# PSUM banks named one by one with a per-phase map; GLA scores and attention heads issued in pairs; attention output produced feature-major

A Trainium2 kernel in Tile, reviewed for correctness before it was run.

## The reference

~~~python
import jax, jax.numpy as jnp
from jax import lax
import numpy as np
D_MODEL = 1024
BATCH = 1
SEQ = 256
DEPTH = 2
GRID_W = 64
CTX_LEN = 256
EPS = 1e-6
N_MOD = 9
MIX_W = D_MODEL
POOL_W = MIX_W // 4
GLA_W = MIX_W // 4
ATT_W = MIX_W // 4
FNET_W = MIX_W - POOL_W - GLA_W - ATT_W
POOL_WINDOWS = (2, 4, 8, 16)
POOL_GW = POOL_W // len(POOL_WINDOWS)
GLA_HEADS = 4
GLA_DV = GLA_W // GLA_HEADS
GLA_DK = GLA_DV // 2
GLA_RANK = 16
GLA_TAU = 16.0
GLA_CHUNK = 64
ATT_HD = 64
ATT_QH = ATT_W // ATT_HD
ATT_KVH = 2
ATT_GROUP = ATT_QH // ATT_KVH
ROPE_FREQS = ATT_HD // 4
ROPE_THETA = 10000.0
Q_BLOCK = 128
FNET_HEADS = 4
FNET_HD = FNET_W // FNET_HEADS
D_FF = 2816
PROJ_SIZES = (POOL_W,
              GLA_HEADS * GLA_DK, GLA_HEADS * GLA_DK, GLA_W, GLA_RANK, GLA_RANK, GLA_W,
              ATT_QH * ATT_HD, ATT_KVH * ATT_HD, ATT_KVH * ATT_HD,
              FNET_W)
D_IN = sum(PROJ_SIZES)
kernel_name = 'hybrid_parallel_group_diffusion_block'
def rmsnorm(x, g):
    xf = x.astype(jnp.float32)
    y = xf * lax.rsqrt(jnp.mean(xf * xf, axis=-1, keepdims=True) + EPS)
    return (y * g.astype(jnp.float32)).astype(x.dtype)
def adaln(h, g, shift, scale):
    return rmsnorm(h, g) * (1 + scale) + shift
def swiglu(h, wg, wu, wd):
    return (jax.nn.silu(h @ wg) * (h @ wu)) @ wd
def half_ffn(h, g, m, wg, wu, wd):
    return h + 0.5 * m[2] * swiglu(adaln(h, g, m[0], m[1]), wg, wu, wd)
def split_proj(p):
    cuts = [int(v) for v in np.cumsum(PROJ_SIZES)[:-1]]
    return jnp.split(p, cuts, axis=-1)
def pool_mix(u, w_pool, s_pool):
    B, N, _ = u.shape
    uf = u.astype(jnp.float32)
    cs = jnp.concatenate([jnp.zeros((B, 1, POOL_W), jnp.float32), jnp.cumsum(uf, axis=1)], axis=1)
    t = jnp.arange(N)
    groups = []
    for gi, w in enumerate(POOL_WINDOWS):
        sl = slice(gi * POOL_GW, (gi + 1) * POOL_GW)
        lo = jnp.clip(t - w // 2, 0, N)
        hi = jnp.clip(t + w - w // 2, 0, N)
        cnt = (hi - lo).astype(jnp.float32)[None, :, None]
        csg = cs[:, :, sl]
        groups.append((csg[:, hi] - csg[:, lo]) / cnt - uf[:, :, sl])
    m = jnp.stack(groups, axis=2).astype(u.dtype)
    y = jnp.einsum('bngc,gcd->bngd', m, w_pool).reshape(B, N, POOL_W)
    return y * s_pool
def gla_scan(q, k, v, g, s0):
    B, H, N, _ = k.shape
    C = GLA_CHUNK
    nc = N // C
    with_out = q is not None
    def to_chunks(a):
        return jnp.moveaxis(a.reshape(B, H, nc, C, a.shape[-1]), 2, 0)
    mask = jnp.tril(jnp.ones((C, C), dtype=bool))
    def step(S, inp):
        if with_out:
            qi, ki, vi, gi = inp
        else:
            ki, vi, gi = inp
        b = jnp.cumsum(gi.astype(jnp.float32), axis=2)
        b_last = b[:, :, -1:, :]
        kf = ki.astype(jnp.float32)
        vf = vi.astype(jnp.float32)
        S_new = jnp.exp(b_last[:, :, 0, :, None]) * S + jnp.einsum('bhck,bhcv->bhkv', kf * jnp.exp(b_last - b), vf)
        if not with_out:
            return S_new, None
        qf = qi.astype(jnp.float32)
        o_inter = jnp.einsum('bhck,bhkv->bhcv', qf * jnp.exp(b), S)
        diff = b[:, :, :, None, :] - b[:, :, None, :, :]
        decay = jnp.exp(jnp.where(mask[:, :, None], diff, -jnp.inf))
        A = jnp.einsum('bhik,bhjk,bhijk->bhij', qf, kf, decay)
        return S_new, o_inter + jnp.einsum('bhij,bhjv->bhiv', A, vf)
    xs = (to_chunks(q), to_chunks(k), to_chunks(v), to_chunks(g)) if with_out else (to_chunks(k), to_chunks(v), to_chunks(g))
    S, o = lax.scan(step, s0, xs)
    if not with_out:
        return None, S
    return jnp.moveaxis(o, 0, 2).reshape(B, H, N, v.shape[-1]), S
def gla_prep(parts, wa, ba):
    q, k, v, rf, rb, og = parts
    B, N, _ = q.shape
    def hd(a, d):
        return a.reshape(B, N, GLA_HEADS, d).transpose(0, 2, 1, 3)
    def log_decay(r, w, b):
        return hd(jax.nn.log_sigmoid((r @ w + b).astype(jnp.float32)) / GLA_TAU, GLA_DK)
    return (hd(q, GLA_DK) * GLA_DK ** -0.5, hd(k, GLA_DK), hd(v, GLA_DV),
            log_decay(rf, wa[0], ba[0]), log_decay(rb, wa[1], ba[1]), og)
def gla_out(o, og, g):
    B, H, N, _ = o.shape
    o = rmsnorm(o, g).transpose(0, 2, 1, 3).reshape(B, N, GLA_W).astype(og.dtype)
    return o * jax.nn.silu(og)
def gla_mix(c_parts, l_parts, wa, ba, g_norm, ctx_out):
    qc, kc, vc, fc, bc, ogc = gla_prep(c_parts, wa, ba)
    ql, kl, vl, fl, bl, ogl = gla_prep(l_parts, wa, ba)
    B = ql.shape[0]
    s0 = jnp.zeros((B, GLA_HEADS, GLA_DK, GLA_DV), jnp.float32)
    rev = lambda a: jnp.flip(a, axis=2)
    oc_f, sc_f = gla_scan(qc if ctx_out else None, kc, vc, fc, s0)
    oc_b, sc_b = gla_scan(rev(qc) if ctx_out else None, rev(kc), rev(vc), rev(bc), s0)
    ol_f, _ = gla_scan(ql, kl, vl, fl, sc_f)
    ol_b, _ = gla_scan(rev(ql), rev(kl), rev(vl), rev(bl), sc_b)
    y_lat = gla_out(ol_f + rev(ol_b), ogl, g_norm)
    if not ctx_out:
        return None, y_lat
    return gla_out(oc_f + rev(oc_b), ogc, g_norm), y_lat
def rope_tables(n):
    rows = n // GRID_W
    row_id = jnp.repeat(jnp.arange(rows, dtype=jnp.float32), GRID_W)
    col_id = jnp.tile(jnp.arange(GRID_W, dtype=jnp.float32), rows)
    freqs = ROPE_THETA ** (-jnp.arange(ROPE_FREQS, dtype=jnp.float32) / ROPE_FREQS)
    ang = jnp.stack([row_id[:, None] * freqs, col_id[:, None] * freqs], axis=1)
    return jnp.cos(ang), jnp.sin(ang)
def rope_2d(x, cos, sin):
    B, N, H, _ = x.shape
    xr = x.astype(jnp.float32).reshape(B, N, H, 2, 2, ROPE_FREQS)
    x1, x2 = xr[..., 0, :], xr[..., 1, :]
    c = cos[None, :, None]
    s = sin[None, :, None]
    out = jnp.stack([x1 * c - x2 * s, x1 * s + x2 * c], axis=-2)
    return out.reshape(B, N, H, ATT_HD).astype(x.dtype)
def gqa_mix(qc, kc, vc, ql, kl, vl, q_g, k_g, cos, sin, ctx_out):
    B, L, _ = kc.shape
    N = ql.shape[1]
    scale = ATT_HD ** -0.5
    def heads(a, h):
        return a.reshape(a.shape[0], a.shape[1], h, ATT_HD)
    kc = rmsnorm(heads(kc, ATT_KVH), k_g)
    vc = heads(vc, ATT_KVH)
    kl = rope_2d(rmsnorm(heads(kl, ATT_KVH), k_g), cos, sin)
    vl = heads(vl, ATT_KVH)
    ql = rope_2d(rmsnorm(heads(ql, ATT_QH), q_g), cos, sin)
    keys = jnp.concatenate([kl, kc], axis=1)
    vals = jnp.concatenate([vl, vc], axis=1)
    nb = N // Q_BLOCK
    qb = ql.reshape(B, nb, Q_BLOCK, ATT_KVH, ATT_GROUP, ATT_HD).swapaxes(0, 1)
    def attend(q_blk):
        s = jnp.einsum('bqkgd,bskd->bkgqs', q_blk, keys).astype(jnp.float32) * scale
        p = jax.nn.softmax(s, axis=-1).astype(vals.dtype)
        return jnp.einsum('bkgqs,bskd->bqkgd', p, vals)
    ol = lax.map(attend, qb).swapaxes(0, 1).reshape(B, N, ATT_W)
    if not ctx_out:
        return None, ol
    qc5 = rmsnorm(heads(qc, ATT_QH), q_g).reshape(B, L, ATT_KVH, ATT_GROUP, ATT_HD)
    s = jnp.einsum('blkgd,bmkd->bkglm', qc5, kc).astype(jnp.float32) * scale
    p = jax.nn.softmax(s, axis=-1).astype(vc.dtype)
    oc = jnp.einsum('bkglm,bmkd->blkgd', p, vc).reshape(B, L, ATT_W)
    return oc, ol
def fnet_mix(u, w_f):
    B, N, _ = u.shape
    z = u.astype(jnp.float32).reshape(B, N, FNET_HEADS, FNET_HD).transpose(0, 2, 1, 3)
    f = jnp.fft.fft2(z, norm='ortho').real
    f = f.transpose(0, 2, 1, 3).reshape(B, N, FNET_W).astype(u.dtype)
    return f @ w_f
def token_mix(pc, pl, pool_w, pool_scale, gla_wa, gla_ba, gla_norm, q_g, k_g, fnet_w, cos, sin, ctx_out):
    cp = split_proj(pc)
    lp = split_proj(pl)
    gc, gl = gla_mix(cp[1:7], lp[1:7], gla_wa, gla_ba, gla_norm, ctx_out)
    ac, al = gqa_mix(cp[7], cp[8], cp[9], lp[7], lp[8], lp[9], q_g, k_g, cos, sin, ctx_out)
    y_lat = jnp.concatenate([pool_mix(lp[0], pool_w, pool_scale), gl, al, fnet_mix(lp[10], fnet_w)], axis=-1)
    if not ctx_out:
        return None, y_lat
    y_ctx = jnp.concatenate([pool_mix(cp[0], pool_w, pool_scale), gc, ac, fnet_mix(cp[10], fnet_w)], axis=-1)
    return y_ctx, y_lat
def setup_inputs(seed: int = 0) -> dict:
    key = jax.random.key(seed)
    ks = jax.random.split(key, 24)
    f32 = jnp.float32
    L, D = DEPTH, D_MODEL
    def nrm(k, shape, s):
        return jax.random.normal(k, shape, f32) * s
    return {
        'x': nrm(ks[0], (BATCH, SEQ, D), 1.0),
        'c': nrm(ks[1], (BATCH, D), 1.0),
        'ctx': nrm(ks[2], (BATCH, CTX_LEN, D), 1.0),
        'c_ctx': nrm(ks[3], (D,), 1.0),
        'w_mod': nrm(ks[4], (L, D, N_MOD * D), 0.5 * D ** -0.5),
        'b_mod': nrm(ks[5], (L, N_MOD * D), 0.01),
        'norm_g': 1.0 + nrm(ks[6], (L, 3, D), 0.02),
        'ffn_wg': nrm(ks[7], (L, 2, D, D_FF), D ** -0.5),
        'ffn_wu': nrm(ks[8], (L, 2, D, D_FF), D ** -0.5),
        'ffn_wd': nrm(ks[9], (L, 2, D_FF, D), D_FF ** -0.5),
        'w_in': nrm(ks[10], (L, D, D_IN), D ** -0.5),
        'w_out': nrm(ks[11], (L, MIX_W, D), MIX_W ** -0.5),
        'pool_w': nrm(ks[12], (L, len(POOL_WINDOWS), POOL_GW, POOL_GW), POOL_GW ** -0.5),
        'pool_scale': 1.0 + nrm(ks[13], (L, POOL_W), 0.1),
        'gla_wa': nrm(ks[14], (L, 2, GLA_RANK, GLA_HEADS * GLA_DK), GLA_RANK ** -0.5),
        'gla_ba': nrm(ks[15], (L, 2, GLA_HEADS * GLA_DK), 0.1),
        'gla_norm': 1.0 + nrm(ks[16], (L, GLA_DV), 0.02),
        'att_qnorm': 1.0 + nrm(ks[17], (L, ATT_HD), 0.02),
        'att_knorm': 1.0 + nrm(ks[18], (L, ATT_HD), 0.02),
        'fnet_w': nrm(ks[19], (L, FNET_W, FNET_W), FNET_W ** -0.5),
        'final_norm': 1.0 + nrm(ks[20], (D,), 0.02),
    }
def reference(x, c, ctx, c_ctx, w_mod, b_mod, norm_g, ffn_wg, ffn_wu, ffn_wd, w_in, w_out,
              pool_w, pool_scale, gla_wa, gla_ba, gla_norm, att_qnorm, att_knorm, fnet_w, final_norm):
    N = x.shape[1]
    cos, sin = rope_tables(N)
    xc = ctx
    for i in range(DEPTH):
        ctx_out = i < DEPTH - 1
        ml = jnp.split((jax.nn.silu(c) @ w_mod[i] + b_mod[i])[:, None, :], N_MOD, axis=-1)
        mc = jnp.split(jax.nn.silu(c_ctx) @ w_mod[i] + b_mod[i], N_MOD, axis=-1)
        x = half_ffn(x, norm_g[i, 0], ml[0:3], ffn_wg[i, 0], ffn_wu[i, 0], ffn_wd[i, 0])
        xc = half_ffn(xc, norm_g[i, 0], mc[0:3], ffn_wg[i, 0], ffn_wu[i, 0], ffn_wd[i, 0])
        pl = adaln(x, norm_g[i, 1], ml[3], ml[4]) @ w_in[i]
        pc = adaln(xc, norm_g[i, 1], mc[3], mc[4]) @ w_in[i]
        yc, yl = token_mix(pc, pl, pool_w[i], pool_scale[i], gla_wa[i], gla_ba[i], gla_norm[i],
                           att_qnorm[i], att_knorm[i], fnet_w[i], cos, sin, ctx_out)
        x = x + ml[5] * (yl @ w_out[i])
        x = half_ffn(x, norm_g[i, 2], ml[6:9], ffn_wg[i, 1], ffn_wu[i, 1], ffn_wd[i, 1])
        if ctx_out:
            xc = xc + mc[5] * (yc @ w_out[i])
            xc = half_ffn(xc, norm_g[i, 2], mc[6:9], ffn_wg[i, 1], ffn_wu[i, 1], ffn_wd[i, 1])
    return rmsnorm(x, final_norm)
_drawn_inputs = setup_inputs
def setup_inputs(seed=0):
    import zlib
    import numpy as np
    out = dict(_drawn_inputs(seed))
    spreads = {}
    factors = {'b_mod': 4.073,
     'norm_g': 5.725,
     'pool_scale': 2.929,
     'gla_ba': 8.0,
     'gla_norm': 8.0,
     'att_qnorm': 8.0,
     'att_knorm': 8.0,
     'final_norm': 2.955}
    for name, (base, spread) in spreads.items():
        noise = np.random.default_rng([zlib.crc32(name.encode()), seed]).standard_normal(out[name].shape)
        drawn = base * np.exp(spread * noise) if base else spread * noise
        out[name] = __import__('jax').numpy.asarray(drawn.astype(out[name].dtype))
    for name, factor in factors.items():
        out[name] = (out[name] * factor).astype(out[name].dtype)
    return out
~~~

## The kernel before

This version passed the check below.

Parts that the change does not touch are left out, as marked.

~~~python
from contextlib import ExitStack
import numpy as np
import concourse.bass as bass
import concourse.tile as tile
from concourse import mybir
from concourse._compat import with_exitstack
F32 = mybir.dt.float32
F32R = mybir.dt.float32r
U8 = mybir.dt.uint8
AF = mybir.ActivationFunctionType
ALU = mybir.AluOpType
AX = mybir.AxisListType
PSUM = bass.MemoryType.PSUM
P = 128
D = 1024
KB = D // P
NL = 256
T = 512
EPS = 1e-6
DFF = 2816
PARTS = ((0, 8), (8, 8), (16, 6))
LEVELS = (64, 32, 16, 8, 4, 2, 1)
CONST_COLS = (("trif", 128), ("trib", 128), ("strf", 128), ("strb", 128), ("hm", 256))
MIXC = sum(n for _, n in CONST_COLS)
def constants():
# ... lines 26 to 39 left out
    freqs = np.float32(10000.0) ** (-np.arange(16, dtype=np.float32) / np.float32(16))
    tok = np.arange(NL)
    ids = np.stack([(tok // 64).astype(np.float32), (tok % 64).astype(np.float32)], 0)
    d = np.arange(64)
# ... lines 44 to 46 left out
    rope = rope.transpose(2, 0, 1, 3).reshape(P, 256).astype(np.float32)
    n = np.arange(NL)
    an = 2 * np.pi * ((n[:, None] * n[None, :]) % NL) / NL
    sc = 1.0 / np.sqrt(256.0 * 64.0)
    dn = np.concatenate([np.cos(an[:, 0:129]) * sc, np.sin(an[:, 1:128]) * sc], axis=1)
    dn = dn.reshape(2, P, 256).transpose(1, 0, 2).reshape(P, 512)
    m = np.arange(64)
# ... lines 54 to 58 left out
    dft = np.concatenate([dn, dd.reshape(P, 256)], axis=1).astype(np.float32)
    inv = np.zeros((P, 2, NL))
    for blk in range(2):
        for hf in range(2):
            w = (2, 4, 8, 16)[2 * blk + hf]
            lo = np.clip(n - w // 2, 0, NL)
            hi = np.clip(n + w - w // 2, 0, NL)
            inv[64 * hf:64 * hf + 64, blk] = 1.0 / (hi - lo)
    inv = inv.reshape(P, 512).astype(np.float32)
    lm = np.zeros((P, len(LEVELS), P), np.float32)
    for k, s in enumerate(LEVELS):
        lm[:, k] = (p[:, None] // (2 * s) == p[None, :] // (2 * s)) & (p[:, None] // s != p[None, :] // s)
    return {"k_base": base, "k_mix": mix, "k_rope": rope, "k_dft": dft, "k_inv": inv,
            "k_lm": lm.reshape(P, -1)}
@with_exitstack
def backbone_kernel(ctx: ExitStack, tc: tile.TileContext, a: dict, out: bass.AP):
    nc = tc.nc
    V, A, TE, SY = nc.vector, nc.scalar, nc.tensor, nc.sync
    cpool = ctx.enter_context(tc.tile_pool(name="cpool", bufs=1))
    wpool = ctx.enter_context(tc.tile_pool(name="wpool", bufs=3))
    npool = ctx.enter_context(tc.tile_pool(name="npool", bufs=1))
    ps = ctx.enter_context(tc.tile_pool(name="ps", bufs=4, space=PSUM))
    uid = [0]
    def nm(s):
        uid[0] += 1
        return f"{s}_{uid[0]}"
    def bank(tag="mm", lab="b"):
        bufs = {"mm": 3, "pa": 2, "sc": 1, "pt": 1, "aux": 1}[tag]
        return ps.tile([P, 512], F32, tag=tag, name=nm(lab), bufs=bufs)
    GQ = nc.gpsimd
    base = cpool.tile([P, 6 * P], F32, name="base")
    ident = base[:, 0:P]
    sel = base[:, P:5 * P].rearrange("p (c q) -> p c q", c=4)
    ones = base[:, 5 * P:6 * P]
    A.dma_start(base[:, 0:P], a["k_base"][:, 0:P])
    mhalf = cpool.tile([P, 8], F32, name="mhalf")
    V.memset(mhalf, -0.5)
    oneb = cpool.tile([P, 1], F32, name="oneb")
    V.memset(oneb, 1.0)
    xT = cpool.tile([P, KB, T], F32, name="xT")
    modT = [cpool.tile([P, 9, KB, 2], F32, name=f"modT{l}") for l in range(2)]
    gsc = [cpool.tile([P, 3, KB, 2], F32, name=f"gsc{l}") for l in range(2)]
    gate = [cpool.tile([P, 2, KB, 2], F32, name=f"gate{l}") for l in range(2)]
    scc = cpool.tile([P, KB, 2], F32, name="scc")
    vt = [cpool.tile([P, P], F32, name=f"vt{i}") for i in range(2)]
    def conditioning(sp):
        crow = sp.tile([16, P], F32, name="crow")
        SY.dma_start(crow[0:8, :], a["c"].rearrange("o (r q) -> (o r) q", q=P))
        SY.dma_start(crow[8:16, :], a["c_ctx"].rearrange("(r q) -> r q", q=P))
        A.activation(scc[:, 0, 0:1], oneb, AF.Silu)
        pt = bank("aux", lab="pt")
        TE.transpose(pt[:, 0:16], crow, ident[0:16, 0:16])
        A.activation(scc, pt[:, 0:16].rearrange("p (v k) -> p k v", v=2), AF.Silu)
    def small_vectors(sp):
        vrow = [sp.tile([P, P], F32, name=f"vrow{l}") for l in range(2)]
# ... lines 114 to 122 left out
        for l in range(2):
            pt = bank(("sc", "aux")[l], lab="pt")
            TE.transpose(pt[:, 0:P], vrow[l], ident)
            V.tensor_copy(vt[l], pt[:, 0:P])
    def load_tokens(sp, tiles):
        n_ = 0
        ss = sp.tile([P, 4], F32, name="ss0")
        junk = sp.tile([P, D], F32, tag="mh", name="junk", bufs=3)
        for s, nmx in ((0, "x"), (1, "ctx")):
            for t in range(2):
                xr = tiles[:, 2 * s + t, :]
                SY.dma_start(xr, a[nmx][0, t * P:(t + 1) * P, :])
                A.activation(junk, xr, AF.Square, accum_out=ss[:, 2 * s + t:2 * s + t + 1])
                for hf in range(2):
                    pt = bank(("mm", "pa")[n_ % 2], lab="pt")
                    n_ += 1
                    for k in range(4):
                        TE.transpose(pt[:, k * P:(k + 1) * P], xr[:, (4 * hf + k) * P:(4 * hf + k + 1) * P], ident)
                    c0 = s * NL + t * P
                    V.tensor_copy(xT[:, 4 * hf:4 * hf + 4, c0:c0 + P],
                                  pt.rearrange("p (k q) -> p k q", k=4))
        return ss
    class First:
        def __init__(self, sp, raws):
            self.sp, self.raws = sp, raws
            self.cp = sp.tile([P, KB, P], F32R, name="cparts")
            V.memset(self.cp.bitcast(F32), 0.0)
            cv = self.cp[:, :, 0:4].rearrange("p k (v h) -> p k v h", h=2)
            A.copy(cv[:, :, :, 0], scc)
            V.tensor_tensor(cv[:, :, :, 1], scc, cv[:, :, :, 0].bitcast(F32), ALU.subtract)
        def load(self, kb):
            raw = self.raws[kb // 2 % 2][:, kb % 2]
# ... lines 155 to 158 left out
        def make(self, kb, raw):
# ... lines 160 to 162 left out
            for q in range(2):
                hi = self.sp.tile([P, 4, 256], F32R, tag="mh", name=nm("mh"), bufs=3)
                lo = self.sp.tile([P, 4, 256], F32R, tag="ml", name=nm("ml"), bufs=3)
# ... lines 166 to 171 left out
            mrow = self.sp.tile([4, 256], F32, tag="mrow", name=nm("mrow"), bufs=2)
# ... lines 173 to 176 left out
            msum = self.sp.tile([P, 2, 2], F32, tag="msum", name=nm("msum"), bufs=2)
# ... lines 178 to 186 left out
    nx = {"raw": 2, "hi": 2}
    def pick(tag, nb, own):
        if own is None:
            turn[tag] += 1
# ... lines 191 to 194 left out
    def rawtile(own=None):
        k = pick("raw", 2, own)
        return k.pop("pool").tile([P, 8, 256], F32, name=nm("raw"), **k)
    def wload(src, n, own=None, pin=False):
        raw = rawtile(own)
        ins = SY.dma_start(raw[:, 0:n, 0:src.shape[1]], src.rearrange("(k p) c -> p k c", p=P))
# ... lines 201 to 203 left out
    def wtiles(own=None):
        k = pick("hi", 3, own)
        pool, tag = k.pop("pool"), k.pop("tag")
        return (pool.tile([P, 8, P], F32R, tag=tag, name=nm("hi"), **k),
                pool.tile([P, 8, P], F32R, tag=tag + "l", name=nm("lo"), **k))
    def wsplit(raw, n, c0, own=None, pin=False):
        hi, lo = wtiles(own)
        i0 = A.copy(hi[:, 0:n, :], raw[:, 0:n, c0:c0 + P])
# ... lines 212 to 215 left out
        return hi, lo
    def ffn_raw(l, i, kind, f2, own=None, pin=False):
        w = a["ffn_wg" if kind == "g" else "ffn_wu"][l, i]
        return wload(w[:, f2 * 256:f2 * 256 + 256], KB, own, pin)
# ... lines 220 to 222 left out
    def mix_first(l):
# ... lines 224 to 229 left out
        return rw, [wsplit(raw_qk, KB, c, True) for c in (0, P)]
    def mm3(o, whl, ahl, kbs, n, tok0=0, first=True, last=True, k0=0):
        wh, wl = whl
        ah, al = ahl
# ... lines 234 to 249 left out
    class Mods:
        def __init__(self, pool, l, m0, m1):
            self.pool, self.l, self.m0, self.m1 = pool, l, m0, m1
            self.red = pool.tile([P, 9, 2, 32], F32, tag=f"red{m0}", name=nm("red"))
# ... lines 254 to 256 left out
        def _steps(self):
            l = self.l
            for m in range(self.m0, self.m1):
                nv = self.nvec(m)
                acc = [self.pool.tile([P, D], F32, tag=f"acc{v}", name=nm("acc")) for v in range(nv)]
                for kb in range(KB):
                    wm = self.pool.tile([P, D], F32, tag="wmb", name=nm("wmb"), bufs=2)
# ... lines 264 to 274 left out
                for v in range(nv):
                    tr = self.pool.tile([P, D], F32, tag="tr", name=nm("tr"))
# ... lines 277 to 294 left out
        def run(self, n=1):
# ... lines 296 to 298 left out
            return True
    def rsqrt(out, ps, tmp, scale):
        n = out.shape[-1]
        V.tensor_scalar(tmp, ps, scale, EPS, op0=ALU.mult, op1=ALU.add)
        nc.gpsimd.tensor_tensor(out, tmp, mhalf[:, 0:n], ALU.pow)
    class Stats:
        def __init__(self, S):
            self.S, self.n = S, len(S) * NL
            self.acc = npool.tile([P, T], F32, tag="ssacc", name=nm("ssacc"))
# ... lines 308 to 310 left out
        def add(self, kb, s=None):
# ... lines 312 to 315 left out
            if kb < KB - 1:
                sq = npool.tile([P, T], F32, tag="sq", name=nm("sq"))
# ... lines 318 to 320 left out
            if self.sq is None:
                self.sq = npool.tile([P, T], F32, tag="sqz", name=nm("sqz"))
            A.activation(self.sq[:, c], xT[:, kb, c], AF.Square)
        def fin(self, s, bc=True):
            pt = bank("sc", lab="ss")
            for k in range(2):
# ... lines 327 to 330 left out
        def spread(self, s, ss, bc=True, pb=None):
            ms = npool.tile([P, 2], F32, tag="ms", name=nm("ms"), bufs=2)
            rr = npool.tile([P, 2], F32, tag="rr", name=nm("rr"), bufs=2)
# ... lines 334 to 341 left out
    def adaln_kb(st, l, g, msh, xhl, s, kb):
        xh, xl = xhl
        c = slice(s * NL, (s + 1) * NL)
        tt = npool.tile([P, NL], F32, tag="tt", name=nm("tt"), bufs=3)
# ... lines 346 to 350 left out
    def xtiles():
        return tuple(npool.tile([P, KB, T], F32R, tag=x, name=nm(x)) for x in ("xh", "xl"))
# ... lines 353 to 358 left out
    def residual(o, m, gt, s):
        c = slice(s * NL, (s + 1) * NL)
        V.scalar_tensor_tensor(xT[:, m, c], o[:, c], gt[:, m, s:s + 1], xT[:, m, c], op0=ALU.mult, op1=ALU.add)
    def down(m_raw, nk, order, yhl, gt, S, new, bg=(), nxt=None, done=lambda m: None):
        n = len(S) * NL
        for mp in range(0, KB, 2):
# ... lines 365 to 383 left out
            for s in S:
# ... lines 385 to 389 left out
                new.fin(s, bc=new.bc)
    def group_kb(outs, ahl, kb, c, low=True):
        ah, al = ahl
        for o, (wh, wl) in outs:
# ... lines 394 to 401 left out
    def half_ffn(l, i, S, st, mods_at=None, done=None, nxt=None):
# ... lines 403 to 406 left out
        with tc.tile_pool(name=nm("ffn"), bufs=2) as fp:
# ... lines 408 to 410 left out
            if ahead:
                raws, first3 = ahead.pop()
            def chunk(kind, f, own=None):
                if (kind, f) in early:
                    return early.pop((kind, f))
# ... lines 416 to 421 left out
            def hidden():
                return (fp.tile([P, 8, T], F32R, tag="hh", name=nm("hh"), bufs=1),
                        fp.tile([P, 8, T], F32R, tag="hl", name=nm("hl"), bufs=1))
            if st is None:
                big = [fp.tile([P, 4 * D], F32, tag=x, name=nm("big"), bufs=1) for x in ("hh", "hl")]
                with tc.tile_pool(name="start", bufs=1) as sp:
# ... lines 428 to 475 left out
            mp_ = tc.tile_pool(name=nm("mods"), bufs=1)
            bga, bgb, flush = mods_at(mp_.__enter__()) if mods_at else ((), (), lambda: None)
            for f0, nf in PARTS:
                hh, hl = hidden()
                for j in range(nf):
# ... lines 481 to 488 left out
                    sg = fp.tile([P, T], F32, tag="sg", name=nm("sg"))
                    hf = fp.tile([P, T], F32, tag="hf", name=nm("hf"))
# ... lines 491 to 496 left out
                if f0 + nf == DFF // P:
                    new = Stats(S)
                    new.bc = done is None
                    flush()
                def rdn(mp, own):
                    return wload(a["ffn_wd"][l, i][f0 * P:(f0 + nf) * P, mp * P:(mp + 2) * P], nf, own)
                down(rdn, nf, range(nf), (hh, hl), gate[l][:, i], S, new, bgb, nxt, done or (lambda m: None))
# ... lines 504 to 507 left out
    def mixer(l, st):
        co = l == 0
        NQ = T if co else NL
        S = (0, 1) if co else (0,)
        TL = (0, 1, 2, 3) if co else (0, 1)
        NT = len(TL)
# ... lines 514 to 516 left out
        def pool_(name):
            return ms.enter_context(tc.tile_pool(name=nm(name), bufs=1))
        fp, pp, ap_, gp = pool_("fnet"), pool_("pool"), pool_("att"), pool_("gp")
        mix = gp.tile([P, MIXC], F32, name=nm("mix"))
# ... lines 521 to 525 left out
        lm = gp.tile([P, len(LEVELS) * P], U8, name=nm("lm"))
        lf = gp.tile([P, 2, T], F32, tag="E", name=nm("lf"), bufs=2)
# ... lines 528 to 530 left out
        rows = gp.tile([P, 3, 64], F32, name=nm("rows"))
        for k, nme in enumerate(("gla_norm", "att_qnorm", "att_knorm")):
            SY.dma_start(rows[:, k, :], a[nme][l][None, :].broadcast_to((P, 64)))
        rT = gp.tile([65, T], F32, tag="E", name=nm("rT"), bufs=2)
        waug = gp.tile([65, 256], F32, name=nm("waug"))
# ... lines 536 to 566 left out
        qk = gp.tile([P, 2, T], F32, name=nm("qk"))
# ... lines 568 to 584 left out
        for t2 in range(2):
# ... lines 586 to 589 left out
            e = gp.tile([P, 2, 256], F32, tag="AT", name=nm("e"), bufs=4)
# ... lines 591 to 598 left out
        bfb = gp.tile([P, 2, T], F32, name=nm("bfb"))
# ... lines 600 to 605 left out
        dec = gp.tile([P, 2, 4], F32, name=nm("dec"))
# ... lines 607 to 609 left out
        for t in range(4):
            TE.transpose(pk[:, t * P:(t + 1) * P], k_[:, t * P:(t + 1) * P], ident)
        ktm = gp.tile([P, 4, P], F32, tag="og", name=nm("ktm"))
        A.copy(ktm.rearrange("p t c -> p (t c)"), pk)
        ORD = ((2, 3, 0), (3, 2, 1))
        Sst = [[None] * 3 for _ in range(2)]
        kxs = []
        for d in range(2):
            psf = bank("pa", lab="psf")
            for k, t in enumerate(ORD[d]):
                TE.matmul(psf[:, k * P:(k + 1) * P], cm["strf" if d == 0 else "strb"], gtile(t, d),
                          start=True, stop=True)
            kx = gp.tile([P, 3, P], F32, tag="kx", name=nm("kx"), bufs=2)
            A.activation(kx.rearrange("p t c -> p (t c)"), psf[:, 0:3 * P], AF.Exp, scale=1.0 / 16)
            for k, t in enumerate(ORD[d]):
                V.tensor_tensor(kx[:, k], kx[:, k], ktm[:, t], ALU.mult)
            kxs.append(kx)
        v_ = gp.tile([P, 4, 256], F32, name=nm("v"))
        def states(d):
            for k, t in enumerate(ORD[d]):
                pu = bank(lab="pus")
                TE.matmul(pu[:, 0:256], kxs[d][:, k], v_[:, t, :], start=True, stop=True)
                sn = gp.tile([P, 256], F32, tag=f"S{d}{k}", name=nm("S"))
                V.tensor_tensor(sn, pu[:, 0:256], cm["hm"], ALU.mult)
# ... lines 634 to 636 left out
        rope = ap_.tile([P, 2, 2, 64], F32, name=nm("rope"))
        SY.dma_start(rope.rearrange("p a t d -> p (a t d)"), a["k_rope"])
        vK = ap_.tile([P, 4, P], F32, name=nm("vK"))
        xqk = ap_.tile([P, 4, 6, 64], F32, name=nm("xqk"))
        qkT = ap_.tile([P, 3, T], F32, name=nm("qkT"))
        msq = ap_.tile([P, 4, 2, 6], F32, name=nm("msq"))
        def prep(t, o, h0, nh):
            x = xqk[:, t, h0:h0 + nh]
            ov = o[:, 0:nh * 64].rearrange("p (h d) -> p h d", d=64)
            sq = ap_.tile([P, 4, 64], F32, tag="t1", name=nm("sq"), bufs=2)[:, 0:nh]
            if h0 == 0:
                A.copy(x.rearrange("p (b g) d -> p g b d", b=2), ov.rearrange("p (g b) d -> p g b d", b=2))
            else:
                A.copy(x, ov)
            A.activation(sq, x, AF.Square)
            m0, m1 = msq[:, t, 0, h0:h0 + nh], msq[:, t, 1, h0:h0 + nh]
            V.tensor_reduce(m0, sq, axis=AX.X, op=ALU.add)
            rsqrt(m1, m0, m0, 1.0 / 64)
            V.tensor_tensor(x, x, m1[:, :, None].broadcast_to((P, nh, 64)), ALU.mult)
            gr = rows[:, 1 if h0 == 0 else 2, None, :].broadcast_to((P, nh, 64))
            V.tensor_tensor(x, x, gr, ALU.mult)
            if t < 2:
                t1 = ap_.tile([P, 4, 64], F32, tag="t1", name=nm("t1"), bufs=2)[:, 0:nh]
# ... lines 660 to 667 left out
            nb = nh // 2
            pt = bank("pt", lab="ptq")
            for b in range(nb):
                TE.transpose(pt[:, b * P:(b + 1) * P],
                             x[:, 2 * b:2 * b + 2].rearrange("p h d -> p (h d)"), ident)
            A.copy(qkT[:, h0 // 2:h0 // 2 + nb, t * P:(t + 1) * P],
                   pt[:, 0:nb * P].rearrange("p (b q) -> p b q", q=P))
        def kv_cb(t, o):
            prep(t, o, 4, 2)
            A.copy(vK[:, t, :], o[:, P:256])
        AT = {}
        def scores(kt, qt, merge):
            for h in range(4):
                pa = bank("pa", lab="pa")
                hp = slice(32 * h, 32 * h + 32)
                for t in TL:
                    c = slice(t * P, (t + 1) * P)
                    TE.matmul(pa[:, c], kt[hp, c], qt[hp, c], start=True, stop=True, tile_position=(32 * h, 0))
                merge(h, pa)
                yield
        def level_operands(li):
            s = LEVELS[li]
            E = gp.tile([P, 2, T], F32, tag="E", name=nm("E"), bufs=2)
            qt, kt = E[:, 0], E[:, 1]
            def vw(x):
                return x[:, 0:NQ].rearrange("p (b h s) -> p b h s", h=2, s=s)
            nb = NQ // (2 * s)
            F, B, Q, K = vw(bf), vw(bb), vw(qt), vw(kt)
            fm = F[:, :, 0, s - 1:s].broadcast_to((P, nb, s))
            bm = B[:, :, 1, 0:1].broadcast_to((P, nb, s))
            V.tensor_tensor(Q[:, :, 1], F[:, :, 1], fm, ALU.subtract)
            V.tensor_tensor(Q[:, :, 0], B[:, :, 0], bm, ALU.subtract)
            if s > 1:
                V.tensor_tensor(K[:, :, 0], fm, F[:, :, 0], ALU.subtract)
                V.tensor_tensor(K[:, :, 1], bm, B[:, :, 1], ALU.subtract)
                A.activation(E[:, :, 0:NQ], E[:, :, 0:NQ], AF.Exp, scale=1.0 / 16)
                V.tensor_tensor(E[:, :, 0:NQ], E[:, :, 0:NQ], qk[:, :, 0:NQ], ALU.mult)
            else:
                A.activation(qt[:, 0:NQ], qt[:, 0:NQ], AF.Exp, scale=1.0 / 16)
                V.tensor_tensor(qt[:, 0:NQ], qt[:, 0:NQ], q_[:, 0:NQ], ALU.mult)
                kt = k_
            return kt, qt
        def levels():
            for h in range(4):
                AT[h] = gp.tile([P, 4, P], F32, tag="AT", name=nm("AT"), bufs=4)
            ops = level_operands(0)
            yield from scores(k_, q_, lambda h, pa: A.mul(AT[h][:, 0:NT].rearrange("p t q -> p (t q)"), pa[:, 0:NQ], 2.0))
            for li in range(len(LEVELS)):
                kt, qt = ops
                if li + 1 < len(LEVELS):
                    ops = level_operands(li + 1)
                mk = lm[:, li * P:(li + 1) * P][:, None, :].broadcast_to((P, NT, P))
                yield from scores(kt, qt, lambda h, pa, mk=mk: V.copy_predicated(
                    AT[h][:, 0:NT], mk, pa[:, 0:NQ].rearrange("p (t q) -> p t q", q=P)))
            yield from outputs()
        prev = {0: ((0, 1), (1, 2)), 1: ((0, 2), (1, 1)), 2: ((1, 0),), 3: ((0, 0),)}
        mg = gp.tile([P, 4, 2, 4], F32, name=nm("mg"))
        def outputs():
            qe = gp.tile([P, 2, T], F32, tag="E", name=nm("qe"), bufs=2)
# ... lines 727 to 730 left out
            for t in TL:
                c = slice(t * P, (t + 1) * P)
                po = bank("pa", lab="pog")
                for k, (d, si) in enumerate(prev[t]):
                    TE.matmul(po[:, 0:256], qe[:, d, c], Sst[d][si], start=(k == 0), stop=False)
                for h in range(4):
                    TE.matmul(po[:, h * 64:h * 64 + 64], AT[h][:, t, :], v_[:, t, h * 64:(h + 1) * 64],
                              start=False, stop=(h == 3))
                pov = po[:, 0:256].rearrange("p (h d) -> p h d", d=64)
                if t % 2:
                    sq = ap_.tile([P, 4, 64], F32, tag="t1", name=nm("sq"), bufs=2)
                else:
                    sq = gp.tile([P, 4, 64], F32, tag="kx", name=nm("sq"), bufs=2)
                A.activation(sq, pov, AF.Square)
                V.tensor_reduce(mg[:, t, 0], sq, axis=AX.X, op=ALU.add)
                rsqrt(mg[:, t, 1], mg[:, t, 0], mg[:, t, 0], 1.0 / 64)
                V.tensor_tensor(sq, pov, mg[:, t, 1, :, None].broadcast_to((P, 4, 64)), ALU.mult)
                V.tensor_tensor(sq, sq, og[:, t].rearrange("p (h d) -> p h d", d=64), ALU.mult)
                to_fm(sq.rearrange("p h d -> p (h d)"), 2, t)
                yield
        yatt = xqk[:, :, 0:4].rearrange("p t h d -> p t (h d)")
        def unit(t, h):
            k0, nk = (0, 4) if t < 2 else (2, 2)
            g, b = h // 2, h % 2
            hp = slice(64 * g, 64 * g + 64)
            nn = nk * P
            sc = bank("sc", lab="sc")
            TE.matmul(sc[:, 0:nn], qkT[hp, b, t * P:(t + 1) * P], qkT[hp, 2, k0 * P:T],
                      start=True, stop=True, tile_position=(64 * g, 0))
            mx = ap_.tile([P, 4], F32, tag="mx", name=nm("mx"), bufs=4)
            V.tensor_reduce(mx[:, 0:1], sc[:, 0:nn], axis=AX.X, op=ALU.max)
            V.tensor_scalar_mul(mx[:, 1:2], mx[:, 0:1], -0.125)
            pr = ap_.tile([P, T], F32, tag="pr", name=nm("pr"), bufs=3)
            A.activation(pr[:, 0:nn], sc[:, 0:nn], AF.Exp, bias=mx[:, 1:2], scale=0.125, accum_out=mx[:, 2:3])
            V.reciprocal(mx[:, 3:4], mx[:, 2:3])
            pt = bank("pt", lab="pt")
            for k in range(nk):
                TE.transpose(pt[:, k * P:(k + 1) * P], pr[:, k * P:(k + 1) * P], ident)
            pT = ap_.tile([P, T], F32, tag="pT", name=nm("pT"), bufs=2)
            A.copy(pT[:, 0:nn], pt[:, 0:nn])
            po = bank("aux", lab="pv")
            for k in range(nk):
                TE.matmul(po[:, 0:64], pT[:, k * P:(k + 1) * P], vK[:, k0 + k, 64 * g:64 * g + 64],
                          start=(k == 0), stop=(k == nk - 1))
            V.tensor_scalar_mul(yatt[:, t, h * 64:h * 64 + 64], po[:, 0:64], mx[:, 3:4])
        def run(g):
            for _ in g:
                pass
        def drive(*streams):
            st_ = [[0, n, g] for g, n in streams]
            while st_:
                e = min(st_, key=lambda e: (e[0] + 0.5) / e[1])
                e[0] += 1
                if next(e[2], "end") == "end":
                    st_.remove(e)
        run(proj_tm(wload(wi[:, 1312:1568], KB), kv_cb, range(4)))
        run(proj_tm(wload(wi[:, 1056:1312], KB), lambda t, o: prep(t, o, 0, 4), TL))
        later = []
        def att_units():
            for t in TL:
                for h in range(4):
                    unit(t, h)
                    if yhl and later:
                        k = later.pop(0)
                        to_fm(yatt[:, k], 4, k)
                    yield
                later.append(t)
        PADW = 272
        up = pp.tile([P, 2, 2, PADW], F32, name=nm("up"))
        u_ = fp.tile([P, 4, 256], F32, name=nm("u"))
        og_ = []
        def dense():
            yield from proj_tm(wload(wi[:, 512:768], KB), lambda t, o: A.copy(v_[:, t, :], o[:, 0:256]), range(4))
            for d in range(2):
                states(d)
                yield
            og = gp.tile([P, 4, 256], F32, tag="og", name=nm("og"))
            og_.append(og)
            yield from proj_tm(wload(wi[:, 800:1056], KB), lambda t, o: A.activation(og[:, t, :], o[:, 0:256], AF.Silu), TL)
            V.tensor_tensor(og[:, 0:NT].rearrange("p t (h d) -> p (t h) d", d=64),
                            og[:, 0:NT].rearrange("p t (h d) -> p (t h) d", d=64),
                            rows[:, 0, None, :].broadcast_to((P, 4 * NT, 64)), ALU.mult)
            yield from proj_tm(wload(wi[:, 1568:1824], KB), lambda t, o: A.copy(u_[:, t, :], o[:, 0:256]), TL)
            V.memset(up.rearrange("p a b c -> p (a b) c")[:, :, 0:8], 0.0)
            V.memset(up.rearrange("p a b c -> p (a b) c")[:, :, 264:272], 0.0)
            raw = wload(wi[:, 0:256], KB)
            for j in range(2):
                proj_fm(raw, j * P, lambda o, j=j: A.copy(up[:, j, 0:len(S), 8:264],
                                                          o[:, 0:NQ].rearrange("p (s c) -> p s c", c=NL)), n=NQ)
                yield
            yield from fnet()
            yield from pool()
        yhl = []
        def ysplit_tiles():
            if not yhl:
                yhl.extend(npool.tile([P, KB, T], F32R, tag=x, name=nm("y")) for x in ("xh", "xl"))
            return yhl
        def to_fm(src, blk0, t):
            yh, yl = ysplit_tiles()
            turn["y"] += 1
            pt = bank(("aux", "sc", "pt")[turn["y"] % 3], lab="pty")
            c = slice(t * P, (t + 1) * P)
            for j in range(2):
                TE.transpose(pt[:, j * P:(j + 1) * P], src[:, j * P:(j + 1) * P], ident)
            pv = pt[:, 0:256].rearrange("p (j q) -> p j q", j=2)
            A.copy(yh[:, blk0:blk0 + 2, c], pv)
            V.tensor_tensor(yl[:, blk0:blk0 + 2, c], pv, yh[:, blk0:blk0 + 2, c].bitcast(F32), ALU.subtract)
        def ysplit(blk, src, c=slice(0, NQ)):
            yh, yl = ysplit_tiles()
            A.copy(yh[:, blk, c], src)
            V.tensor_tensor(yl[:, blk, c], src, yh[:, blk, c].bitcast(F32), ALU.subtract)
        def pool():
            inv = pp.tile([P, 2, NL], F32, name=nm("inv"))
            SY.dma_start(inv.rearrange("p a c -> p (a c)"), a["k_inv"])
            pw = pp.tile([P, 2, P], F32, name=nm("pw"))
            V.memset(pw, 0.0)
            for g in range(4):
                hf = slice(64 * (g % 2), 64 * (g % 2) + 64)
                SY.dma_start(pw[hf, g // 2, hf], a["pool_w"][l, g])
            Z = slice(0, len(S))
            lo_, hi_, al_ = slice(0, 64), slice(64, P), slice(0, P)
            for j in range(2):
                sa = pp.tile([P, 2, PADW], F32, tag="sa", name=nm("sa"))
                sb = pp.tile([P, 2, PADW], F32, tag="sb", name=nm("sb"))
                def addsh(o, i, pr, r0, r1, d0, d1):
                    V.tensor_tensor(o[pr, Z, r0:r1], i[pr, Z, r0 + d0:r1 + d0], i[pr, Z, r0 + d1:r1 + d1], ALU.add)
                addsh(sa, up[:, j], al_, 1, 272, -1, 0)
                if j == 0:
                    addsh(sb, sa, hi_, 2, 271, -1, 1)
                else:
                    addsh(sb, sa, al_, 2, 271, -1, 1)
                    addsh(sa, sb, al_, 4, 269, -2, 2)
                    addsh(sb, sa, hi_, 8, 264, -4, 4)
                ml = pp.tile([P, 2, NL], F32, tag="ml", name=nm("ml"))
                iv = inv[:, j, None, :].broadcast_to((P, len(S), NL))
                for pr, src in ((lo_, sa), (hi_, sb)):
                    V.tensor_tensor(ml[pr, Z], src[pr, Z, 8:264], iv[pr], ALU.mult)
                V.tensor_tensor(ml[:, Z], ml[:, Z], up[:, j, Z, 8:264], ALU.subtract)
                py = bank(lab="pyp")
                TE.matmul(py[:, 0:NQ], pw[:, j, :], ml[:, Z].rearrange("p s c -> p (s c)"), start=True, stop=True)
                scl = vt[1][:, 96 + 2 * l + j:97 + 2 * l + j]
                yh, yl = yhl
                A.mul(yh[:, j, 0:NQ], py[:, 0:NQ], scl)
                V.scalar_tensor_tensor(yl[:, j, 0:NQ], py[:, 0:NQ], scl, yh[:, j, 0:NQ].bitcast(F32),
                                       op0=ALU.mult, op1=ALU.subtract)
                yield
        def fnet():
            dn = fp.tile([P, 2, 256], F32, name=nm("dn"))
            SY.dma_start(dn.rearrange("p t c -> p (t c)"), a["k_dft"][:, 0:512])
            df = fp.tile([P, 2, 512], F32, tag="ab", name=nm("df"))
# ... lines 881 to 884 left out
            wz = fp.tile([P, 2, 2, 256], F32, name=nm("wz"))
            for z in range(2):
                pw_ = bank(lab="pwz")
                for k in range(2):
                    TE.matmul(pw_[:, k * 256:(k + 1) * 256], dd[:, z, :], fw[:, k, :], start=True, stop=True)
                A.copy(wz[:, z].rearrange("p k c -> p (k c)"), pw_)
            yield
            ab = fp.tile([P, 2, 2, 256], F32, tag="ab", name=nm("ab"))
            for s in S:
                pa = bank(lab="pab")
                for fb in range(2):
                    for t in range(2):
                        TE.matmul(pa[:, fb * 256:(fb + 1) * 256], u_[:, 2 * s + t, fb * P:(fb + 1) * P], dn[:, t, :],
                                  start=(t == 0), stop=(t == 1))
                A.copy(ab[:, s].rearrange("p f c -> p (f c)"), pa)
                yield
                for m in range(2):
                    py = bank(lab="pyf")
                    for z, c in ((0, slice(0, 129)), (1, slice(129, 256))):
                        for fb in range(2):
                            TE.matmul(py[:, c], wz[:, z, fb, m * P:(m + 1) * P], ab[:, s, fb, c],
                                      start=(fb == 0), stop=(fb == 1))
                    y2 = fp.tile([P, 127], F32, tag="y2", name=nm("y2"))
                    yy = fp.tile([P, NL], F32, tag="yy", name=nm("yy"))
                    A.copy(y2, py[:, 129:256])
                    A.copy(yy[:, 0:129:128], py[:, 0:129:128])
                    V.tensor_tensor(yy[:, 1:128], py[:, 1:128], y2, ALU.add)
                    V.tensor_tensor(yy[:, 255:128:-1], py[:, 1:128], y2, ALU.subtract)
                    ysplit(6 + m, yy, slice(s * NL, (s + 1) * NL))
                    yield
        steps = 4 + 2 + 2 * NT + 2 + 1 + 3 * len(S) + 2
        drive((levels(), 32 + NT), (att_units(), 4 * NT), (dense(), steps))
        yh, yl = yhl
        for t in later:
            to_fm(yatt[:, t], 4, t)
        ms.close()
        new = Stats(S)
        new.bc = True
        with tc.tile_pool(name=nm("wout"), bufs=1) as xp:
            xtra.append(xp)
            turn.update(hi=-1)
            down(lambda mp, own: wload(a["w_out"][l][:, mp * P:(mp + 2) * P], KB, mp < 4), KB, (0, 1, 6, 7, 4, 5, 2, 3),
                 (yh, yl), modT[l][:, 5], S, new, nxt=lambda: ffn_first(l, 1))
            xtra.pop()
        return new
    def background(ra, rb, *jobs):
        def at(pool):
            q = [Mods(pool, *j) for j in jobs]
            def f(n):
                acc = [0.0]
                def g():
                    acc[0] += n
                    while acc[0] >= 1:
                        acc[0] -= 1
                        while q and not q[0].run():
                            q.pop(0)
                return g
            return [f(ra)], [f(rb)], f(1000)
# ... lines 943 to 949 left out
    def finish(m):
        V.tensor_scalar_mul(xT[:, m, NL:T], xT[:, m, 0:NL], vt[0][:, 112 + m:113 + m])
        for t in range(2):
            key = t, m // 4
            if key not in fin:
                fin[key] = bank((("pt", "aux"), ("mm", "pa"))[m // 4][t], lab="pt")
            if m != 4:
                for k in (4, 5) if m == 5 else (m,):
                    TE.transpose(fin[key][:, k % 4 * P:k % 4 * P + P], xT[:, k, NL + t * P:NL + (t + 1) * P], ident)
    st = half_ffn(1, 1, (0,), st, done=finish)
    with tc.tile_pool(name="fin", bufs=1) as fp:
        for hf in range(2):
            for t in range(2):
                o = fp.tile([P, 512], F32, name=nm("o"))
                if t:
                    A.activation(o, fin[t, hf], AF.Copy, scale=st.rr[0][:, t:t + 1])
                else:
                    V.tensor_scalar_mul(o, fin[t, hf], st.rr[0][:, t:t + 1])
                SY.dma_start(out[0, t * P:(t + 1) * P, hf * 512:(hf + 1) * 512], o)
_INS = ['x', 'c', 'ctx', 'c_ctx', 'w_mod', 'b_mod', 'norm_g', 'ffn_wg', 'ffn_wu', 'ffn_wd', 'w_in', 'w_out',
        'pool_w', 'pool_scale', 'gla_wa', 'gla_ba', 'gla_norm', 'att_qnorm', 'att_knorm', 'fnet_w', 'final_norm']
_OUTS = [((1, 256, 1024), 'float32')]
def kernel(**inputs):
    import concourse.bacc as _bacc
    from concourse.bass_utils import run_bass_kernel_spmd as _run
    nc = _bacc.Bacc("TRN2", target_bir_lowering=False, num_devices=1)
    arrays, args = {}, {}
    feed = {n: np.ascontiguousarray(inputs[n]) for n in _INS}
    feed.update(constants())
    for name, v in feed.items():
        arrays[f"in_{name}_dram"] = v
        args[name] = nc.dram_tensor(f"in_{name}_dram", v.shape, mybir.dt.from_np(v.dtype), kind="ExternalInput").ap()
    outs = [nc.dram_tensor(f"out_{i}_dram", shape, mybir.dt.from_np(np.dtype(dt)), kind="ExternalOutput").ap()
            for i, (shape, dt) in enumerate(_OUTS)]
    with tile.TileContext(nc, schedule_with_timeline_sim=True) as tc:
        backbone_kernel(tc, args, outs[0])
    r = _run(nc, [arrays], core_ids=[0])
    return r.results[0]["out_0_dram"]
~~~

## The change

The change gives every PSUM tile a named bank and switches the map between the dense phases and the mixer, so the mixer gets two score banks without exceeding eight. GLA scores are issued two heads at a time on different row tiles. Attention handles both KV heads together, normalises the probabilities before their transpose, and runs the value product on two column tiles so the result is already feature-major. This removes the later transposes of the attention output. Buffer counts and scratch tiles are adjusted to keep SBUF within budget.

~~~diff
--- before.py
+++ after.py
@@ -76,16 +76,21 @@
     V, A, TE, SY = nc.vector, nc.scalar, nc.tensor, nc.sync
     cpool = ctx.enter_context(tc.tile_pool(name="cpool", bufs=1))
     wpool = ctx.enter_context(tc.tile_pool(name="wpool", bufs=3))
     npool = ctx.enter_context(tc.tile_pool(name="npool", bufs=1))
-    ps = ctx.enter_context(tc.tile_pool(name="ps", bufs=4, space=PSUM))
+    ps = ctx.enter_context(tc.tile_pool(name="ps", bufs=1, space=PSUM))
     uid = [0]
     def nm(s):
         uid[0] += 1
         return f"{s}_{uid[0]}"
+    DENSE_BANKS = {"mm": (0, 1, 2), "pa": (3, 4), "sc": (5,), "pt": (6,), "aux": (7,)}
+    MIXER_BANKS = {"mm": (0, 1), "pa": (2, 3), "sc": (4, 5), "pt": (6,), "aux": (7,)}
+    banks = dict(DENSE_BANKS)
+    taken = {}
     def bank(tag="mm", lab="b"):
-        bufs = {"mm": 3, "pa": 2, "sc": 1, "pt": 1, "aux": 1}[tag]
-        return ps.tile([P, 512], F32, tag=tag, name=nm(lab), bufs=bufs)
+        own = banks[tag]
+        taken[tag] = taken.get(tag, -1) + 1
+        return ps.tile([P, 512], F32, tag=f"bank{own[taken[tag] % len(own)]}", name=nm(lab), bufs=1)
     GQ = nc.gpsimd
     base = cpool.tile([P, 6 * P], F32, name="base")
     ident = base[:, 0:P]
     sel = base[:, P:5 * P].rearrange("p (c q) -> p c q", c=4)
@@ -676,15 +681,17 @@
             prep(t, o, 4, 2)
             A.copy(vK[:, t, :], o[:, P:256])
         AT = {}
         def scores(kt, qt, merge):
-            for h in range(4):
-                pa = bank("pa", lab="pa")
-                hp = slice(32 * h, 32 * h + 32)
+            for h0 in (0, 2):
+                pas = [bank("pa", lab="pa") for _ in range(2)]
                 for t in TL:
                     c = slice(t * P, (t + 1) * P)
-                    TE.matmul(pa[:, c], kt[hp, c], qt[hp, c], start=True, stop=True, tile_position=(32 * h, 0))
-                merge(h, pa)
+                    for h, pa in enumerate(pas, h0):
+                        hp = slice(32 * h, 32 * h + 32)
+                        TE.matmul(pa[:, c], kt[hp, c], qt[hp, c], start=True, stop=True, tile_position=(32 * h, 0))
+                for h, pa in enumerate(pas, h0):
+                    merge(h, pa)
                 yield
         def level_operands(li):
             s = LEVELS[li]
             E = gp.tile([P, 2, T], F32, tag="E", name=nm("E"), bufs=2)
@@ -748,32 +755,49 @@
                 V.tensor_tensor(sq, sq, og[:, t].rearrange("p (h d) -> p h d", d=64), ALU.mult)
                 to_fm(sq.rearrange("p h d -> p (h d)"), 2, t)
                 yield
         yatt = xqk[:, :, 0:4].rearrange("p t h d -> p t (h d)")
-        def unit(t, h):
-            k0, nk = (0, 4) if t < 2 else (2, 2)
-            g, b = h // 2, h % 2
-            hp = slice(64 * g, 64 * g + 64)
-            nn = nk * P
-            sc = bank("sc", lab="sc")
-            TE.matmul(sc[:, 0:nn], qkT[hp, b, t * P:(t + 1) * P], qkT[hp, 2, k0 * P:T],
-                      start=True, stop=True, tile_position=(64 * g, 0))
+        def softmax(sc, nn):
             mx = ap_.tile([P, 4], F32, tag="mx", name=nm("mx"), bufs=4)
             V.tensor_reduce(mx[:, 0:1], sc[:, 0:nn], axis=AX.X, op=ALU.max)
             V.tensor_scalar_mul(mx[:, 1:2], mx[:, 0:1], -0.125)
-            pr = ap_.tile([P, T], F32, tag="pr", name=nm("pr"), bufs=3)
+            pr = ap_.tile([P, T], F32, tag="pr", name=nm("pr"), bufs=2)
             A.activation(pr[:, 0:nn], sc[:, 0:nn], AF.Exp, bias=mx[:, 1:2], scale=0.125, accum_out=mx[:, 2:3])
             V.reciprocal(mx[:, 3:4], mx[:, 2:3])
-            pt = bank("pt", lab="pt")
-            for k in range(nk):
-                TE.transpose(pt[:, k * P:(k + 1) * P], pr[:, k * P:(k + 1) * P], ident)
-            pT = ap_.tile([P, T], F32, tag="pT", name=nm("pT"), bufs=2)
-            A.copy(pT[:, 0:nn], pt[:, 0:nn])
-            po = bank("aux", lab="pv")
-            for k in range(nk):
-                TE.matmul(po[:, 0:64], pT[:, k * P:(k + 1) * P], vK[:, k0 + k, 64 * g:64 * g + 64],
-                          start=(k == 0), stop=(k == nk - 1))
-            V.tensor_scalar_mul(yatt[:, t, h * 64:h * 64 + 64], po[:, 0:64], mx[:, 3:4])
+            V.tensor_scalar_mul(pr[:, 0:nn], pr[:, 0:nn], mx[:, 3:4])
+            return pr
+        def tile_heads(t):
+            k0, nk = (0, 4) if t < 2 else (2, 2)
+            nn = nk * P
+            pTs = {}
+            for b in range(2):
+                scs = [bank("sc", lab="sc") for _ in range(2)]
+                for g in range(2):
+                    hp = slice(64 * g, 64 * g + 64)
+                    TE.matmul(scs[g][:, 0:nn], qkT[hp, b, t * P:(t + 1) * P], qkT[hp, 2, k0 * P:T],
+                              start=True, stop=True, tile_position=(64 * g, 0))
+                prs = [softmax(scs[g], nn) for g in range(2)]
+                for g in range(2):
+                    pt = bank("pt", lab="pt")
+                    for k in range(nk):
+                        TE.transpose(pt[:, k * P:(k + 1) * P], prs[g][:, k * P:(k + 1) * P], ident)
+                    pT = pTs[g, b] = ap_.tile([P, T], F32, tag="pT", name=nm("pT"), bufs=4)
+                    A.copy(pT[:, 0:nn], pt[:, 0:nn])
+                yield
+            pv = bank("aux", lab="pv")
+            for g in range(2):
+                for k in range(nk):
+                    for b in range(2):
+                        TE.matmul(pv[64 * b:64 * b + 64, g * P:(g + 1) * P], vK[:, k0 + k, 64 * g:64 * g + 64],
+                                  pTs[g, b][:, k * P:(k + 1) * P], start=(k == 0), stop=(k == nk - 1),
+                                  tile_position=(0, 64 * b))
+            A.copy(yatt[:, t], pv[:, 0:256])
+        def y_heads(t):
+            yh, yl = ysplit_tiles()
+            c = slice(t * P, (t + 1) * P)
+            src = yatt[:, t].rearrange("p (g q) -> p g q", g=2)
+            A.copy(yh[:, 4:6, c], src)
+            V.tensor_tensor(yl[:, 4:6, c], src, yh[:, 4:6, c].bitcast(F32), ALU.subtract)
         def run(g):
             for _ in g:
                 pass
         def drive(*streams):
@@ -782,20 +806,20 @@
                 e = min(st_, key=lambda e: (e[0] + 0.5) / e[1])
                 e[0] += 1
                 if next(e[2], "end") == "end":
                     st_.remove(e)
+        banks.update(MIXER_BANKS)
         run(proj_tm(wload(wi[:, 1312:1568], KB), kv_cb, range(4)))
         run(proj_tm(wload(wi[:, 1056:1312], KB), lambda t, o: prep(t, o, 0, 4), TL))
         later = []
         def att_units():
             for t in TL:
-                for h in range(4):
-                    unit(t, h)
-                    if yhl and later:
-                        k = later.pop(0)
-                        to_fm(yatt[:, k], 4, k)
-                    yield
+                yield from tile_heads(t)
+                if yhl:
+                    while later:
+                        y_heads(later.pop(0))
                 later.append(t)
+                yield
         PADW = 272
         up = pp.tile([P, 2, 2, PADW], F32, name=nm("up"))
         u_ = fp.tile([P, 4, 256], F32, name=nm("u"))
         og_ = []
@@ -903,21 +927,22 @@
                     for z, c in ((0, slice(0, 129)), (1, slice(129, 256))):
                         for fb in range(2):
                             TE.matmul(py[:, c], wz[:, z, fb, m * P:(m + 1) * P], ab[:, s, fb, c],
                                       start=(fb == 0), stop=(fb == 1))
-                    y2 = fp.tile([P, 127], F32, tag="y2", name=nm("y2"))
-                    yy = fp.tile([P, NL], F32, tag="yy", name=nm("yy"))
+                    both = pp.tile([P, 2, PADW], F32, tag=("sa", "sb")[m], name=nm("yy"))
+                    yy, y2 = both[:, 0, 0:NL], both[:, 1, 0:127]
                     A.copy(y2, py[:, 129:256])
                     A.copy(yy[:, 0:129:128], py[:, 0:129:128])
                     V.tensor_tensor(yy[:, 1:128], py[:, 1:128], y2, ALU.add)
                     V.tensor_tensor(yy[:, 255:128:-1], py[:, 1:128], y2, ALU.subtract)
                     ysplit(6 + m, yy, slice(s * NL, (s + 1) * NL))
                     yield
         steps = 4 + 2 + 2 * NT + 2 + 1 + 3 * len(S) + 2
-        drive((levels(), 32 + NT), (att_units(), 4 * NT), (dense(), steps))
+        drive((levels(), 16 + NT), (att_units(), 3 * NT), (dense(), steps))
         yh, yl = yhl
         for t in later:
-            to_fm(yatt[:, t], 4, t)
+            y_heads(t)
+        banks.update(DENSE_BANKS)
         ms.close()
         new = Stats(S)
         new.bc = True
         with tc.tile_pool(name=nm("wout"), bufs=1) as xp:
~~~

## The check

The check is the build for the chip, then a run in the instruction-level simulator with its race detector on. The run must end, and the outputs must be finite and agree with the reference within bounds. The ways it can end:

A. it passes
B. a data race: two accesses to the same memory (SBUF, PSUM or DRAM) that nothing orders, a PSUM bank conflict among them
C. a semaphore race: a wait that different increments can meet, or an increment or clear that is not ordered with a wait and can change what the wait sees
D. deadlock or hang: instructions wait on each other for ever, whether the build finds the cycle, the simulator stops, or the run times out
E. NaN or inf turns up in an output or on the way
F. wrong values: finite, but they differ from the reference by more than the check allows
G. a read of memory that was never written or still holds another tile's data, or an access out of bounds
H. the build refuses the kernel: no space, an operand or instruction that the hardware rules do not allow, or a check of the builder such as low-precision accumulation
I. the chip stops the program with an error

## The review, before the run

**PV accumulation: safe.** `pv[64 * b:64 * b + 64, g * P:(g + 1) * P]` keeps two groups open in one bank. They lie on partitions 0-63 and 64-127, so in different quadrants. The Trainium skill's "PSUM" page says a start clears written bits only over the bank and the quadrants written, and leaves data alone. When `g=1` starts, both `g=0` groups have finished all `nk` steps, so nothing is lost. Column tile `(0, 64 * b)` matches the output's start partition.

**Layout: safe.** Reference column `(2g+b)*64+d` is block `4+g`, partition `64b+d`. `pv` holds exactly that, and `y_heads` maps `(g q)` onto blocks 4:6. The contraction is over keys in both `vK` and `pT`. Scaling `pr` by the reciprocal before the product is equivalent, and the query slice of `xqk` has been consumed by `prep` before `yatt` overwrites it.

**Paired scores: safe.** Two consecutive `bank("pa")` calls on a two-entry map always give different banks. The two row tiles of a pair therefore never share a bank, and each merge reads its own bank.

**Softmax tiles: safe.** There are two `pr` per `b`, four `pT` per token tile and four `mx`. All are released before the next first write needs them.

**fnet scratch: safe.** `yy` is written at 0, 128, 1:128 and 129:256. `pool()` uses `sa` and `sb` only after `fnet()` ends.

**Stream order: safe.** For layer 0, `outputs` first writes y at weight 16.5/20 = 0.825, after fnet's first `ysplit` at 18.5/25 = 0.74. For layer 1 it is 0.917 against 0.806. The old `xh` readers are therefore already issued. `y_heads` is guarded by `yhl`, and the leftovers are flushed at the end.

**SBUF.** `pT` adds 4 KiB, `pr` drops 2 KiB, and `y2` plus `yy` free 1.5 KiB. The net is about +512 B per partition, a small risk.

**Bank rotation against long-lived tiles: least trusted.** The old tags were pools. With `"mm": 3`, a tile held for a long time left two free slots, and the next tile took whichever was free. Now `own[taken[tag] % len(own)]` fixes the bank at the call, with `bufs=1` per bank. This is harmless only when tiles are released in allocation order, or when no held tile's release depends on a later tile bound to its bank.

`finish` breaks that order. At `m == 4` it takes `fin[0,1]` from `mm` and `fin[1,1]` from `pa`. Both stay live through the transposes of blocks 4 to 7 and the final scaled reads. Meanwhile `down` still needs output banks for m = 5, 6 and 7. The body of `down` is not shown, so two natural forms are worked out:

- All outputs on `mm`, one per m. If `fin` is call i, then o5 = i+1, o6 = i+2 and o7 = i+3, which equals i modulo 3. That is the bank `fin[0,1]` holds.
- Alternating `mm`/`pa` on even/odd m. If `fin[1,1]` is call j on `pa`, then o5 = j+1 and o7 = j+2, which equals j modulo 2. That is the bank `fin[1,1]` holds.

Either way, o7's first write waits for the release of a `fin` tile. That tile cannot be released until `TE.transpose` of block 7. The transpose reads `xT[:, 7]`, which `residual` writes from o7. This is a closed cycle over a slot, which the build reports as a deadlock.

The old code's delay of block 4's transpose to m = 5 suggests that `done(m)` runs between successive outputs, which is the ordering that closes the cycle. Allocating m = 4 and 5 as a pair before `done(4)`, or the opposite parity, would escape it. Held accumulators in the start phase carry the same hazard if they share a tag with rotating tiles.

Chances: A 0.31, B 0.03, C 0.01, D 0.51, E 0.01, F 0.04, G 0.02, H 0.06, I 0.01.

Forecast: D

## The result

The version deadlocked.

~~~text
DeadlockException: Deadlock detected!
Tile po_2212_14281 (needed by I-14307, InstMatmult from kernel.py::243) is waiting for a slot of tag 'bank3' of pool 'ps' (bufs=1); all of that tag's slots are held by pt_2201_14237.
If the tiles on a line above must be live at the same time, raise bufs= for their tag or give some of them another tag.
  line 1009, in kernel: with tile.TileContext(nc, schedule_with_timeline_sim=True) as tc:
~~~

## The repair

A later version passed the same check. Against the failing version:

~~~diff
--- before.py
+++ after.py
@@ -971,19 +971,25 @@
     st = half_ffn(0, 1, (0, 1), st, background(1.5, 0.6, (1, 0, 5)), nxt=lambda: ffn_first(1, 0))
     st = half_ffn(1, 0, (0, 1), st, background(1, 0.75, (1, 5, 9)), nxt=lambda: mix_first(1))
     st = mixer(1, st)
     fin = {}
     def finish(m):
         V.tensor_scalar_mul(xT[:, m, NL:T], xT[:, m, 0:NL], vt[0][:, 112 + m:113 + m])
         for t in range(2):
             key = t, m // 4
             if key not in fin:
-                fin[key] = bank((("pt", "aux"), ("mm", "pa"))[m // 4][t], lab="pt")
+                tag = (("pt", "aux"), ("mm", "pa"))[m // 4][t]
+                fin[key] = bank(tag, lab="pt")
+                if m >= 4:
+                    own = banks[tag]
+                    n = taken[tag] % len(own)
+                    banks[tag] = own[n + 1:] + own[:n]
+                    taken[tag] = -1
             if m != 4:
                 for k in (4, 5) if m == 5 else (m,):
                     TE.transpose(fin[key][:, k % 4 * P:k % 4 * P + P], xT[:, k, NL + t * P:NL + (t + 1) * P], ident)
     st = half_ffn(1, 1, (0,), st, done=finish)
     with tc.tile_pool(name="fin", bufs=1) as fp:
         for hf in range(2):
             for t in range(2):
                 o = fp.tile([P, 512], F32, name=nm("o"))
                 if t:
~~~

## Why

**The lines.** The change replaced a pool of slots by a fixed assignment. `bank` now picks `own[taken[tag] % len(own)]` when it is called, and each resulting tag has `bufs=1`. Before, `"pa": 2` meant two interchangeable slots. If one was held for long, the next tiles could take turns in the other. Now every second `pa` tile is bound to the same bank, whether or not that bank is free.

In the last `half_ffn(1, 1, (0,), st, done=finish)`, the function `finish` takes long-lived tiles from these rotations with `fin[key] = bank((("pt", "aux"), ("mm", "pa"))[m // 4][t], lab="pt")`. For blocks 4 to 7 these are `fin[0,1]` on `mm` and `fin[1,1]` on `pa`. By then `banks.update(DENSE_BANKS)` has run, so `pa` is `(3, 4)`.

**Reading the message.** The holder, `pt_2201_14237`, has label `pt` and sits in `bank3`, a `pa` bank. That fits `fin[1,1]`. The waiter, `po_2212_14281`, has a higher `nm` number, so its `bank` call comes later in code order. After the holder, the next `pa` call gets bank 4 and the one after that gets bank 3.

**The cycle, in code order.**
1. `finish(4)` calls `bank` for `fin[1,1]` but writes nothing, because of `if m != 4`.
2. `finish(5)` transposes blocks 4 and 5 into it. This is its first write, so here it takes the only slot of `bank3`.
3. It keeps the slot through the transposes of blocks 6 and 7. Only the read `A.activation(o, fin[t, hf], AF.Copy, scale=st.rr[0][:, t:t + 1])` ends its life.
4. The waiter's first write comes after step 2, since tiles of one tag are first written in code order. If it is a `down` output, as its label and matmul suggest, it belongs to block 6 or 7.

The waiter needs the slot that the holder has. The holder cannot be released until blocks 6 and 7 have been transposed. Those transposes read `xT[:, m, NL:T]`, which `finish` scales from `xT[:, m, 0:NL]`, and `residual` writes that half from the outputs of those blocks. Neither side can move.

**The repair.** The cure is `banks[tag] = own[n + 1:] + own[:n]`. With `own = (3, 4)` and `n = 0` it leaves `(4,)`, and `taken[tag] = -1` restarts the count. Later `pa` tiles all go to bank 4, one after another, as the old pool would have allowed. The same lines take the bank of `fin[0,1]` out of `mm` and leave two. The cyclic order of the remaining banks is kept.

This is a cure, not a silencing: the hold is unchanged, and no later request is bound to the held bank. The guard `if m >= 4` leaves `pt` and `aux` alone; they have one bank each, and removal would leave an empty map.

The paired scores, the attention rewrite, `y_heads`, the fnet scratch and the mixer's bank map have no part in the fault. The repair does not touch them, and the later version passes.

**Not settled.** The body of `down` is not printed, so the exact block of the waiter is not known. Block 7 fits if odd blocks take `pa` one at a time. Whether `mm` would have deadlocked as well is also open, since the message names only `bank3`.

## On a chip

This build never yields a program for the chip: the exception is raised at `with tile.TileContext(nc, schedule_with_timeline_sim=True) as tc`, when slots are assigned. It is still a real fault of the program, not a fussy check, because under this bank assignment, with tiles of one tag first written in code order, no order of the instructions meets both needs; this rests on the code as far as it is printed and on the tool message. Writing the outputs of blocks 6 and 7 before the first transpose into the holder would be a different program order.

## The review in hindsight

The review was right, and the deciding step was that the rotation "is harmless only when tiles are released in allocation order", or when no held tile's release depends on a later tile bound to its bank, followed by looking for a tile that breaks this order. It found `finish`, and its second form names `fin[1,1]` on `pa`, which fits the reported holder and bank. The first form, with all outputs on `mm`, is not the deadlock reported.

One flaw is real. The review dates the hold from the call at `m == 4`. The slot is given at the first write, and `if m != 4` puts that write in `finish(5)`. This step rules out block 5 as the waiter: any output first written after `finish(5)` and bound to a held bank closes the cycle, whether it is block 6 or 7. The guess about `down` is needed all the same, since the order of the `bank` calls decides which output is bound to that bank. The inference that the delayed transpose of block 4 shows where `done(m)` runs is confirmed only in part by the message: the holder has a lower `nm` number than the waiter, so `finish(4)` ran before that `po` tile was taken.

## What to carry to other kernels

When a pool of interchangeable slots is replaced by a fixed round-robin over single-slot tags, list every tile that outlives its neighbours and count the later calls modulo the number of banks. A pool lets the next tile use whichever slot is free; a fixed rotation comes back to the held bank however idle the others are. If the holder is written first and its release depends on the tile bound to that bank, the build deadlocks. Either take a long-held bank out of the rotation, after checking that the banks left are enough for the tiles live together, or give that tile a tag of its own if one of the eight banks is free for it.
